# A change to a kernel

A Trainium2 kernel in raw Bass. Each change is traced through the code before it is run; then its result is given, and at the end why.

## The inputs

From the reference program:

~~~python
D_MODEL = 1024
BATCH = 1
SEQ = 512
DEPTH = 1
MIX_WIDTH = D_MODEL
MLSTM_WIDTH = MIX_WIDTH // 2
ATTN_WIDTH = MIX_WIDTH - MLSTM_WIDTH
MLSTM_HEADS = 4
MLSTM_HEAD_DIM = MLSTM_WIDTH // MLSTM_HEADS
MLSTM_QKV_BLOCK = 4
MLSTM_CONV = 5
MLSTM_CHUNK = 64
ATTN_HEAD_DIM = 64
ATTN_HEADS = ATTN_WIDTH // ATTN_HEAD_DIM
DILATED_PATTERNS = ((128, 1), (512, 4), (2048, 16))
ATTN_BLOCK = 64
REL_BUCKETS = 32
REL_MAX_DIST = 1024
N_EXPERTS = 16
EC_CAPACITY_FACTOR = 2
D_FF_EXPERT = 2 * D_MODEL
NORM_EPS = 1e-6
N_MOD = 6
PROJ_WIDTHS = (MLSTM_WIDTH, MLSTM_WIDTH, MLSTM_HEADS, MLSTM_HEADS, MLSTM_HEADS, MLSTM_HEADS,
               ATTN_WIDTH, ATTN_WIDTH, ATTN_WIDTH)
PROJ_TOTAL = sum(PROJ_WIDTHS)
DEPTH_2 = 2
N_META = 16
CHUNK = 128
PAD = (-N_META) % CHUNK
RET_HEADS = 4
RET_DK = 48
RET_DV = 96
RET_QK = RET_HEADS * RET_DK
RET_W = RET_HEADS * RET_DV
POOL_WINDOWS = (2, 4, 8, 16)
POOL_GROUP = 64
POOL_W = len(POOL_WINDOWS) * POOL_GROUP
FOX_HEADS = 6
FOX_DH = 64
def setup_inputs(seed=0):
    out = dict(first_inputs(seed))
    for name, value in second_inputs(seed + 1).items():
        if name != "x":
            out[name + "_2"] = value
    return out
def setup_inputs(seed=0):
    import zlib
    import numpy as np
    out = dict(_drawn_inputs(seed))
    spreads = {}
    factors = {'b_ada': 2.781,
     'norm1_g': 7.167,
     'conv_b': 5.921,
     'b_igate': 8.0,
     'mlstm_norm_g': 8.0,
     'mlstm_skip': 8.0,
     'q_norm_g': 8.0,
     'k_norm_g': 8.0,
     'rel_bias': 4.047,
     'norm2_g': 7.776,
     'b_router': 8.0,
     'ln_emb_g_2': 5.21,
     'ln_emb_b_2': 5.007,
     'ret_gn_g_2': 8.0,
     'ln1_g_2': 3.84,
     'ln1_b_2': 3.758,
     'ln2_g_2': 4.111,
     'ln2_b_2': 3.891}
    for name, (base, spread) in spreads.items():
        noise = np.random.default_rng([zlib.crc32(name.encode()), seed]).standard_normal(out[name].shape)
        drawn = base * np.exp(spread * noise) if base else spread * noise
        out[name] = jnp.asarray(drawn.astype(out[name].dtype))
    for name, factor in factors.items():
        out[name] = (out[name] * factor).astype(out[name].dtype)
    return out
~~~

## The kernel

This version passes the check below. Parts that the changes do not touch are left out, as marked.

~~~python
import math
from contextlib import ExitStack
import numpy as np
import concourse.bass as bass
from concourse import mybir
F32 = mybir.dt.float32
FR = mybir.dt.float32r
ALU = mybir.AluOpType
ACT = mybir.ActivationFunctionType
AX_X = mybir.AxisListType.X
P = 128
S = 512
D = 1024
KC = D // P
TT = S // P
# ... lines 16 to 21 stand in the diff
EPS1 = 1e-6
ROW_ADA, ROW_N1, ROW_C, ROW_N2, ROW_CW, ROW_CB, ROW_MG, ROW_SK, ROW_QG, ROW_KG = 0, 48, 56, 64, 72, 92, 96, 100, 104, 105
FIRST = 64
ROWS_A = 106
GROUP = 37
ROWS_B = 16 + 2 * GROUP
DIFFS = 2 * S - 1
ARENA = 24800
META = 16
L2 = S + META
LAYERS = 2
RH, RK, RV = 4, 48, 96
FH, FD = 6, 64
# ... lines 35 to 43 left out
class Plan:
    def __init__(self, stages, base=0):
        self.first, self.size, self.base, self.total = {}, {}, base, 0
        self.start = base
        for name, n in stages:
            assert name not in self.first
            self.first[name], self.size[name] = self.total, n
            self.total += n
    def layer(self, l):
        p = Plan([], self.base)
        p.first, p.size, p.total = self.first, self.size, self.total
        p.start = l * self.total + self.base
        return p
    def count(self, stage, i=None):
        return self.start + (self.first[stage] + (self.size[stage] if i is None else i + 1))
    def claim(self, pe, banks, freed, stage, i):
        n = self.first[stage] + i
        if self.base or n >= len(banks):
            pe.wait_ge(freed, self.start + (n + 1 - len(banks)))
        return banks[(n + (self.start if self.base else 0)) % len(banks)]
    def take(self, eng, banks, filled, stage, i):
        n = self.first[stage] + i
        eng.wait_ge(filled, self.start + (n + 1))
        return banks[(n + (self.start if self.base else 0)) % len(banks)]
def program(nc, a, out):
    with ExitStack() as ctx:
        def sb(name, shape):
            return ctx.enter_context(nc.sbuf_tensor(name, shape, F32))
        def sem(name):
            return ctx.enter_context(nc.semaphore(name))
# ... lines 74 to 77 left out
        with ExitStack() as names:
            ring = names.enter_context(nc.sbuf_tensor("ring", [P, NSLOT, SLOT], F32))
            arena = names.enter_context(nc.sbuf_tensor("arena", [P, ARENA], F32))
        with ExitStack() as names:
            ring_r = names.enter_context(nc.sbuf_tensor("ring_r", [P, NSLOT, SLOT], F32))
            first_r = names.enter_context(nc.sbuf_tensor("first_r", [P, KC * S], F32))
        with ExitStack() as names:
            names.enter_context(nc.sbuf_tensor("ring_room", [P, NSLOT, SLOT], F32))
            arena_r = names.enter_context(nc.sbuf_tensor("arena_r", [P, ARENA], F32))
        with ExitStack() as names:
            wring = names.enter_context(nc.sbuf_tensor("wring", [P, NSLOT2, SLOT2], F32))
# ... lines 89 to 96 left out
        hT = region(R0, KC * S, "p (c t) -> p c t", c=KC)
# ... lines 98 to 104 left out
        xT = region(R3, KC * S, "p (c t) -> p c t", c=KC)
# ... lines 106 to 117 left out
        gates = region(R4 + 2816, 5 * S, "p (k t) -> p k t", k=5)
# ... lines 119 to 127 left out
        E = region(R3 + 12304, 2 * 2 * S, "p (a d t) -> p a d t", a=2, d=2)
# ... lines 129 to 133 left out
        shared = sb("shared", [P, 2176])
        def share(start, n, pattern=None, rows=P, **kw):
            part = shared[0:rows, start:start + n]
            return part.rearrange(pattern, **kw) if pattern else part
# ... lines 138 to 144 stand in the diff
        mu, rstd = share(0, L2), share(528, L2)
        negc = share(1056, L2, rows=FH)
        pwL = share(1584, 2 * P, "p (c d) -> p c d", c=2)
        rotm, tri = share(1840, P), share(1968, P)
# ... lines 149 to 153 left out
        colsA = sb("colsA", [P, ROWS_A])
        colsB = sb("colsB", [P, ROWS_B])
# ... lines 156 to 160 left out
        bgate = sb("bgate", [40, 2])
# ... lines 162 to 170 left out
        bvec = arena[0:AH, R3 + 6144 + 0:R3 + 6144 + DIFFS]
# ... lines 172 to 174 left out
        def first_mods():
            return [(name, 1) for name in ("modrow0", "modrow1", "modcol0", "modrow2", "modcol1", "modrow3", "modcol2", "modcol3")]
        def attention_stages():
            for u in range(AU + 2):
# ... lines 179 to 183 left out
                    yield f"aout{u - 2}", 1
                if u in MOD_ROW_AT:
                    yield f"modrow{MOD_ROW_AT[u]}", 1
                if u - 1 in MOD_ROW_AT:
# ... lines 188 to 194 stand in the diff
        A = Plan([("ms1p", 1), ("ms1", 1)] + [st for t in range(TT) for st in [(f"av{t}", 1), (f"ss{t}", 1)]] + [(f"ss{c}", 1) for c in range(4, 8)]
                 + [("sigo", MH), ("probT", AU), ("yaT", 4), ("qkm", 2 * MH)] + [(f"rows{h}", 2) for h in range(MH)]
                 + [("ms2p", 1), ("ms2", 1), ("h2tok", 2 * TT)])
        v_filled, v_freed = sem("v_filled"), sem("v_freed")
# ... lines 199 to 207 left out
        asq_done, qk_normed, gneg_done = sem("asq_done"), sem("qk_normed"), sem("gneg_done")
        bvec_out, hankel_in, hankel_used = sem("bvec_out"), sem("hankel_in"), sem("hankel_used")
        qz_done, logits_done, prob_done = sem("qz_done"), sem("logits_done"), sem("prob_done")
        factor_done, factor_cut, weight_done = sem("factor_done"), sem("factor_cut"), sem("weight_done")
# ... lines 212 to 218 stand in the diff
        w_ada = a["w_ada"][0].rearrange("(c p) n -> p c n", p=P)
        w_out = a["w_out"][0].rearrange("(c p) n -> p c n", p=P)
        Q_W, K_W, V_W, XM_W, O_W = range(5)
        IN_COLS = (1040, 1552, 2064, 0, 512)
        def row_used(i):
            return v_filled, V.count(f"modrow{i}")
        q_used, k_used, v_used = (v_filled, V.count("aqT")), (v_filled, V.count("akT")), (a_filled, A.count(f"av{TT - 1}"))
        xm_used, o_used = (v_filled, V.count("xm")), (a_filled, A.count("sigo"))
        LOADS = [*((f"ada{i}", 3 + i, None) for i in range(4)), ("in0", 7, None), ("in1", 4, row_used(1)), ("in2", 6, row_used(3)),
                 ("in3", 8, q_used), ("in4", 5, k_used), ("ada4", 7, v_used), ("ada5", 7, row_used(4)), ("ada6", 4, xm_used), ("ada7", 8, xm_used),
                 ("ada11", 7, row_used(5)), ("out0", 4, row_used(6)), ("out1", 8, row_used(7)), ("ada8", 3, o_used), ("ada9", 5, o_used), ("ada10", 6, o_used)]
        SLOT_OF = {name: place % NSLOT for name, place, _ in LOADS}
        NTH = {name: sum(place % NSLOT == SLOT_OF[name] for _, place, _ in LOADS[:n + 1]) for n, (name, _, _) in enumerate(LOADS)}
        PRE = [sum(place % NSLOT == k for _, place, _ in LOADS) for k in range(NSLOT)]
        HIGH_SLOT = [place % NSLOT for place in (8, 5, 7, 4, 6)]
# ... lines 234 to 378 left out
        AE = Plan(moments("E"), base=A.count("h2tok"))
# ... lines 380 to 392 left out
        UNITS = in_units + [[("w_out_2", 256 * i, 256, 0)] for i in range(4)]
# ... lines 394 to 410 left out
        def unit_part(l, n, high, of=wring_r):
            words = unit_rows(n) * sum(cols for _, _, cols, _ in UNITS[n])
            return of[:, unit_slot(l, n), HALF2 * high:HALF2 * high + words]
# ... lines 414 to 426 left out
        w_high, w_low, h_low = sem("w_high"), sem("w_low"), sem("h_low")
# ... lines 428 to 441 left out
        def _(sp):
            sp.dma_start(xtok, a["x"][0].rearrange("(t p) d -> p t d", p=P)).then_inc(x_in, 16)
            for name, _, free in LOADS:
                if free is not None:
                    sp.wait_ge(*free)
                sp.dma_start(chunks(ring[:, SLOT_OF[name], :]), load_source(name)).then_inc(loaded[SLOT_OF[name]], 16)
            for j in range(6):
# ... lines 449 to 451 left out
                sp.wait_ge(v_filled, (V.count("modrow11"), V.count("mix"), V.count("mix", 3), V.count("mix", 3), V.count("mix"), V.count("mix"))[j])
# ... lines 453 to 467 left out
            def layer_unit(l, n):
                slot, at = unit_slot(l, n), 0
# ... lines 470 to 480 left out
                for name, col, cols, row in UNITS[n]:
                    step = a[name].shape[2]
                    src = bass.AP(a[name].tensor, l * a[name].shape[1] * step + row * step + col, [[step, P], [P * step, rows], [1, cols]])
                    sp.dma_start(unit_view(l, n, False, wring)[:, :, at:at + cols], src).then_inc(loaded2[slot], 16)
# ... lines 485 to 494 left out
        def _(pool):
# ... lines 496 to 507 left out
                               base=3, pattern=[[4, 32]], channel_multiplier=-1).then_inc(pool_const, 1)
            for i, nm in enumerate(("w_q_blk", "w_k_blk", "w_v_blk")):
                pool.dma_start(wraw[:, i, :, :], a[nm][0].rearrange("(h g) i j -> (g i) h j", h=MH)).then_inc(wraw_in, 16)
            pool.wait_ge(dve_const, 9)
            pool.wait_ge(wgate_in, 16)
# ... lines 513 to 526 stand in the diff
            pool.wait_ge(bvec_out, 16)
            load_hankel(0)
            input_low(XM_W)
            input_low(O_W)
            for h in range(AH):
                if h >= 1:
                    pool.wait_ge(v_filled, V.count(f"toep{h - 1}"))
                    load_hankel(h)
                i, k = h // 4, h % 2
                at, words = SLOT_OF[f"out{i}"], slice(2048 * k, 2048 * k + 2048)
                src, high, low = ring[:, at, words], ring_r[:, OUT_HIGH_SLOT[i], words], ring_r[:, at, words]
                if h % 4 < 2:
                    pool.wait_ge(loaded[at], 16 * NTH[f"out{i}"])
                    pool.wait_ge(*OUT_HIGH_FREE[i])
                    pool.tensor_copy(high.bitcast(FR), src).then_inc(out_high, 1)
                else:
                    pool.wait_ge(out_high, 2 * i + 2)
                    pool.tensor_tensor(low.bitcast(FR), src, high, ALU.subtract).then_inc(out_low, 1)
# ... lines 545 to 563 left out
            pool.wait_ge(v_freed, V.count("rankE"))
# ... lines 565 to 572 left out
            for n in range(3):
                pool.wait_ge(w_high, n + 1)
                pool.tensor_tensor(unit_part(0, n, False).bitcast(FR), unit_part(0, n, False, wring), unit_part(0, n, True), ALU.subtract).then_inc(w_low, 1)
# ... lines 576 to 585 left out
            for l in range(LAYERS):
# ... lines 587 to 597 left out
                def mean(rows, c, s, last=False):
                    link(pool.tensor_tensor(s[rows, PADW:2 * PADW], s[rows, PADW:2 * PADW], wcorr[rows, c, :], ALU.mult))
                    link(pool.tensor_scalar(s[rows, PADW:W_], s[rows, PADW:W_], winv[rows, c:c + 1], None, ALU.mult))
                    minus = pool.tensor_tensor(sumA[rows, c, PADW:W_], s[rows, PADW:W_], upad[rows, c, PADW:W_], ALU.subtract)
# ... lines 602 to 605 left out
                low, high, full = slice(0, 64), slice(64, 128), slice(0, 128)
                link(pool.tensor_tensor(sumA[:, :, 1:W_], upad[:, :, 1:W_], upad[:, :, 0:W_ - 1], ALU.add))
                link(pool.tensor_tensor(sumB[high, 3:W_], sumA[high, 0, 3:W_], sumA[high, 0, 1:W_ - 2], ALU.add))
                mean(low, 0, sumA[:, 0, :])
                mean(high, 0, sumB)
                link(pool.tensor_tensor(sumB[:, 3:W_], sumA[:, 1, 3:W_], sumA[:, 1, 1:W_ - 2], ALU.add))
                link(pool.tensor_tensor(sumA[:, 1, 7:W_], sumB[:, 7:W_], sumB[:, 3:W_ - 4], ALU.add))
                link(pool.tensor_tensor(sumB[high, 15:W_], sumA[high, 1, 15:W_], sumA[high, 1, 7:W_ - 8], ALU.add))
                mean(low, 1, sumA[:, 1, :])
                mean(high, 1, sumB, last=True)
                pool.wait_ge(pooled, l + 1)
# ... lines 617 to 625 stand in the diff
            def vec(rows, r, ap, n):
                act.dma_start(rows[r:r + n, :], ap.rearrange("(r p) -> r p", p=P)).then_inc(vecA_in if rows is rowsA and r < FIRST else vecB_in, 16)
            vec(rowsA, ROW_C, a["c"][0], 8)
            vec(rowsA, ROW_ADA, a["b_ada"][0], 48)
            vec(rowsA, ROW_N1, a["norm1_g"][0], 8)
            act.dma_start(wgate_rows, w_in[:, :, 1024:1040]).then_inc(wgate_in, 16)
            act.wait_ge(dve_const, 9)
            for k, nm in enumerate(("b_igate", "b_fgate")):
                for q in range(2):
                    act.dma_start(bgate[32 * q:32 * q + 8, k:k + 1], a[nm][0].rearrange("d (h o) -> (d h) o", o=1)).then_inc(gate_in, 16)
            def take(stage, i=0):
                return A.take(act, abank, a_filled, stage, i)
            act.wait_ge(v_freed, V.count("colsA"))
            act.activation(cs[:], colsA[:, ROW_C:ROW_C + 8], ACT.Silu).then_inc(silu_c, 1)
            for c in range(KC):
                act.wait_ge(v_freed, V.count("xT", c))
                act.activation(sq[:, c, :], xT[:, c, :], ACT.Square).then_inc(sq_done, 1)
# ... lines 643 to 645 left out
            def input_high(i):
                at = SLOT_OF[f"in{i}"]
                act.wait_ge(loaded[at], 16 * NTH[f"in{i}"])
                if HIGH_FREE[i] is not None:
                    act.wait_ge(*HIGH_FREE[i])
                act.activation(ring_r[:, HIGH_SLOT[i], :].bitcast(FR), ring[:, at, :], ACT.Copy).then_inc(in_high, 1)
# ... lines 652 to 669 left out
            act.dma_start(btab, a["const_buckets"]).then_inc(bias_in, 16)
            input_high(Q_W)
            act.dma_start(x_d, arena[:, R3:R3 + 4096]).then_inc(x_stored, 16)
            for c in range(KC):
# ... lines 674 to 680 stand in the diff
            act.activation(tmp, tmp, ACT.Exp, scale=-1.0).then_inc(act_step, 1)
            act.wait_ge(act_step, 2)
            act.activation(tmp, tmp, ACT.Ln, bias=1.0).then_inc(logf_part, 1)
            input_high(V_W)
            def square_qk(c):
                act.wait_ge(v_freed, V.count("aqT" if c < 4 else "akT", c % 4))
                if c >= 4:
                    act.wait_ge(qk_scaled, c - 3)
# ... lines 689 to 705 left out
            act.activation(gates[0:40, 4, :], gates[0:40, 4, :], ACT.Exp, scale=-1.0).then_inc(expm_done, 1)
            for u in range(AU + 1):
# ... lines 708 to 713 left out
                if u >= 1:
                    v = u - 1
                    b = take("probT", v)
                    if v >= 2:
                        act.wait_ge(v_filled, V.count(f"aout{v - 2}"))
                    act.activation(probT[:, v % 2, :], b[:, :], ACT.Copy).then_inc(a_freed, 1)
            for c in range(4):
                b = take("yaT", c)
                act.activation(y_hi[:, 4 + c, :].bitcast(FR), b[:, :], ACT.Copy).then_inc(y_high, 1)
# ... lines 723 to 731 left out
            for h in range(MH):
                for jt in range(TT):
                    u = h * TT + jt
                    for d in range(2):
# ... lines 736 to 738 left out
                        elif u >= 2:
                            act.wait_ge(v_freed, V.count(f"score{(u - 2) // TT}", (u - 2) % TT))
# ... lines 741 to 753 left out
            for h in range(MH):
                for t in range(TT):
                    act.wait_ge(v_freed, V.count(f"hout{h}", 2 * t + 1))
# ... lines 757 to 763 left out
            for h in range(MH):
                act.wait_ge(ym_done, h + 1)
                act.activation(y_hi[:, h, :].bitcast(FR), yT[:, h, :], ACT.Copy).then_inc(y_high, 1)
            act.dma_start(wrout[:], a["w_router"][0].rearrange("(c p) e -> p c e", p=P)).then_inc(rout_in, 16)
            act.dma_start(brout[:], a["b_router"]).then_inc(rout_in, 16)
            for c in range(KC):
                act.wait_ge(v_freed, V.count("mix", c))
# ... lines 771 to 774 left out
            for c in range(KC):
                act.wait_ge(h2_scaled, c + 1)
# ... lines 777 to 791 left out
            with act.Fori(0, NE) as e:
                for g in range(2):
                    act.wait_ge(gu_done, 8 * e + 4)
                    act.activation(sg[:, g, :], G_BANK[g][:, :], ACT.Silu).then_inc(silu_done, 1)
                    if g == 0:
                        act.wait_ge(selT_done, e + 1)
                        act.activation(selT_r.bitcast(FR), SELT_BANK[:, :], ACT.Copy).then_inc(selT_copied, 1)
# ... lines 799 to 805 left out
                for i in range(2):
                    act.wait_ge(gate_copied, e + 1)
                    act.activation(ye_hi[:, 512 * i:512 * i + 512].bitcast(FR), Y_BANK[i][:, :], ACT.Copy, scale=slot_gate[:, 0:1]).then_inc(ye_high, 1)
# ... lines 809 to 830 left out
            def weights_high(l, n):
# ... lines 832 to 834 left out
                act.activation(unit_part(l, n, True).bitcast(FR), unit_part(l, n, False, wring), ACT.Copy).then_inc(w_high, 1)
# ... lines 836 to 844 left out
            for l in range(LAYERS):
                VLl, ALl = VL.layer(l), AL.layer(l)
                def take(stage, i=0):
                    return ALl.take(act, apair, a_filled, stage, i)
                def mix_high(c):
                    act.activation(mix_hi[:, c, :].bitcast(FR), mixT[:, c, :], ACT.Copy).then_inc(m_high, 1)
# ... lines 851 to 918 left out
                def heads_out(pr):
                    act.wait_ge(fo_filled, FP * l + pr + 1)
                    act.activation(mix_hi[:, 5 + pr, 0:S].bitcast(FR), abank[3][:, :], ACT.Copy).then_inc(m_high, 1)
                    act.wait_ge(turnM_filled, (FU + 1) * (FP * l + pr + 1))
                    act.activation(mix_hi[:, 5 + pr, S:L2].bitcast(FR), abank[2][:, 2 * P:2 * P + META], ACT.Copy).then_inc(m_high, 1)
# ... lines 924 to 940 left out
                act.wait_ge(w_high, LU * l + OP_U + 4)
# ... lines 942 to 949 left out
                def hidden_high(g, n):
                    act.wait_ge(v_freed, VLl.count(f"fu{g}", n))
                    act.activation(hid_hi[:, n, 0:S if last else L2].bitcast(FR), hidden[:, n, 0:S if last else L2], ACT.Copy).then_inc(hid_high, 1)
# ... lines 953 to 970 left out
        def _(dve):
# ... lines 972 to 976 left out
            def take(stage, i=0):
                return V.take(dve, vbank, v_filled, stage, i)
# ... lines 979 to 982 left out
            dve.memset(wgate[:], 0.0).then_inc(dve_const, 1)
            dve.memset(bgate[:], 0.0).then_inc(dve_const, 1)
# ... lines 985 to 989 left out
            for c in range(KC):
                dve.tensor_copy(xT[:, c, :], take("xT", c)[:, :]).then_inc(v_freed, 1)
            dve.tensor_copy(colsA[:, 0:FIRST], take("colsA")[:, 0:FIRST]).then_inc(v_freed, 1)
            dve.wait_ge(silu_c, 1)
            dve.tensor_copy(cs32[:], cs[:].rearrange("p (c o) -> p c o", o=1).broadcast_to([P, KC, 32])).then_inc(cs_ready, 1)
            def mod_row(i):
                b = take(f"modrow{i}")
                if i >= 2:
                    dve.wait_ge(v_filled, V.count(f"modcol{i - 2 if i < 4 else i - 1}"))
                dve.tensor_copy(mod_buffer(i), b[:, :]).then_inc(v_freed, 1)
            def mod_col(i):
                f = slice(4 * i, 4 * i + 4)
                dve.tensor_tensor(mod[:, f], take(f"modcol{i}")[:, 0:4], colsA[:, f], ALU.add).then_inc(v_freed, 1)
# ... lines 1003 to 1008 left out
            def normed_rows(c):
                dve.tensor_tensor(hT[:, c, :], xT[:, c, :], rms1[:], ALU.mult).then_inc(h_normed, 1)
# ... lines 1011 to 1019 left out
            dve.wait_ge(v_freed, V.count("modcol3"))
            dve.wait_ge(h_normed, KC)
            link(dve.scalar_tensor_tensor(g1s[:], mod[:, 8:16], 1.0, colsA[:, ROW_N1:ROW_N1 + 8], ALU.add, ALU.mult))
            def stream_low(c):
                dve.wait_ge(h_high, c + 1)
                dve.wait_ge(h_used, c + 1)
# ... lines 1026 to 1037 stand in the diff
            for c in range(4):
                dve.tensor_copy(ak[:, c, :], take("akT", c)[:, :]).then_inc(v_freed, 1)
            dve.tensor_copy(colsA[:, FIRST:ROWS_A], take("colsA2")[:, FIRST:ROWS_A]).then_inc(v_freed, 1)
            dve.tensor_copy(colsB[:], take("colsB")[:, 0:ROWS_B]).then_inc(v_freed, 1)
            for i in range(3):
                lo, hi = 400 * i, min(400 * i + 400, DIFFS)
                dve.tensor_copy(bvec[:, lo:hi], take("bvec", i)[0:AH, 0:hi - lo]).then_inc(v_freed, 1)
            dve.wait_ge(logf_part, 1)
            link(dve.scalar_tensor_tensor(gates[0:40, 1, :], gates[0:40, 1, :], 0.0, gates[0:40, 2, :], ALU.min, ALU.subtract))
            dve.memset(gates[0:40, 3, :], 0.0)
            dve.memset(gates[0:40, 4, :], 0.0)
            dve.memset(negM[:], 0.0)
            link(dve.memset(gates[0:40, 2, :], 1.0))
            for q, way in ((0, 1), (32, -1)):
                rows = slice(q, q + 8)
                Bc = gates[rows, 4, ::way]
                link(dve.tensor_tensor_scan(Bc, gates[rows, 2, ::way], gates[rows, 1, ::way], 0.0, ALU.mult, ALU.add))
            for q, way in ((0, 1), (32, -1)):
                rows = slice(q, q + 8)
                link(dve.tensor_tensor(gates[rows, 3, :], gates[rows, 0, :], gates[rows, 4, :], ALU.subtract))
                link(dve.tensor_tensor_scan(negM[rows, ::way], gates[rows, 3, ::way], gates[rows, 3, ::way], 0.0, ALU.max, ALU.max))
                link(dve.tensor_tensor(gates[rows, 4, :], gates[rows, 4, :], negM[rows, :], ALU.add))
                dve.tensor_scalar(negM[rows, :], negM[rows, :], -1.0, None, ALU.mult).then_inc(m_done, 1)
            link(dve.tensor_scalar(qg8[:], colsA[:, ROW_QG:ROW_QG + 1], 1.0 / math.sqrt(AD), None, ALU.mult))
            for c in range(8):
# ... lines 1063 to 1066 left out
                dve.scalar_tensor_tensor(x_, x_, g_, asq[:, c % 4, :], ALU.mult, ALU.mult).then_inc(qk_scaled, 1)
                if c >= 4:
                    dve.tensor_copy(xm[:, c - 4, 2:S + 2], take("xm", c - 4)[:, :]).then_inc(v_freed, 1)
                if c == 7:
                    dve.wait_ge(qk_scaled, 8)
# ... lines 1072 to 1074 left out
            dve.wait_ge(v_freed, V.count("gcol"))
# ... lines 1076 to 1079 left out
            for u in range(AU + 2):
                if u < AU:
                    h, qt = divmod(u, TT)
                    if qt == 0:
                        if h >= 2:
                            dve.wait_ge(v_filled, V.count(f"logits{u - TT - 1}"))
# ... lines 1086 to 1089 left out
                        dve.wait_ge(v_freed, V.count(f"toep{h}"))
# ... lines 1091 to 1097 left out
                    dve.wait_ge(v_freed, V.count(f"logits{u}"))
# ... lines 1099 to 1109 left out
            for c in range(4):
                dve.wait_ge(y_high, c + 1)
                dve.tensor_tensor(f_lo[:, 4 + c, :].bitcast(FR), A.take(dve, abank, a_filled, "yaT", c)[:, :], y_hi[:, 4 + c, :], ALU.subtract).then_inc(a_freed, 1)
# ... lines 1113 to 1132 left out
            for h in range(MH):
# ... lines 1134 to 1141 left out
                for t in range(TT):
# ... lines 1143 to 1152 left out
                    dve.wait_ge(v_freed, V.count(f"hout{h}", 2 * t))
                    dve.scalar_tensor_tensor(hn, vpsum[:, k + 1, 0:MD], den[:, 1, 1:2], hn, ALU.mult, ALU.add).then_inc(v_freed, 1)
                    dve.wait_ge(v_freed, V.count(f"hout{h}", 2 * t + 1))
# ... lines 1156 to 1161 left out
            def output_low(h):
                dve.wait_ge(y_high, 4 + h + 1)
                dve.tensor_tensor(f_lo[:, h, :].bitcast(FR), yT[:, h, :], y_hi[:, h, :], ALU.subtract).then_inc(y_low, 1)
            for h in range(MH):
                link(dve.tensor_scalar(xc[:, h, :], xc[:, h, :], colsA[:, ROW_SK + h:ROW_SK + h + 1], None, ALU.mult))
                b = take("ymT", h)
                dve.scalar_tensor_tensor(yT[:, h, :], b[:, :], colsA[:, ROW_MG + h:ROW_MG + h + 1], xc[:, h, :],
                                         ALU.mult, ALU.add).then_inc(v_freed, 1)
                dve.wait_ge(v_freed, V.count("ymT", h))
# ... lines 1171 to 1175 left out
            for c in range(KC):
                dve.scalar_tensor_tensor(x2[:, c, :], take("mix", c)[:, :], mod[:, 16 + c:17 + c], xre[:, c, :],
                                         ALU.mult, ALU.add).then_inc(v_freed, 1)
# ... lines 1179 to 1181 left out
            for c in range(KC):
                dve.scalar_tensor_tensor(h2T[:, c, :], x2[:, c, :], g2s[:, c:c + 1], rms1[:], ALU.mult, ALU.mult).then_inc(h2_scaled, 1)
            for t in range(TT):
                dve.tensor_copy(rlog[:, t, :], take("route", t)[:, 0:NE]).then_inc(v_freed, 1)
            dve.wait_ge(v_freed, V.count("route"))
# ... lines 1187 to 1189 left out
            dve.tensor_tensor(rlog[:], rlog[:], by_token(rst[:, 0, :], NE), ALU.subtract).then_inc(rexp_ready, 1)
# ... lines 1191 to 1197 left out
            dve.wait_ge(v_freed, V.count("affE"))
# ... lines 1199 to 1206 left out
            dve.wait_ge(v_freed, V.count("rankE"))
# ... lines 1208 to 1240 left out
            def norm(plan, k, src, gain, n, bias=None, whole=False):
# ... lines 1242 to 1247 left out
                def stream_low(c):
                    dve.wait_ge(normed, KC * n + c + 1)
                    dve.scalar_tensor_tensor(h_lo[:, c, 0:w].bitcast(FR), H[:, c, 0:w], bias[:, c:c + 1], h_hi[:, c, 0:w],
                                             ALU.add, ALU.subtract).then_inc(h_low, 1)
# ... lines 1252 to 1291 left out
            for l in range(LAYERS):
                VLl, ALl = VL.layer(l), AL.layer(l)
                def take(stage, i=0):
                    return VLl.take(dve, vpair, v_filled, stage, i)
# ... lines 1296 to 1301 left out
                def mix_low(c):
                    dve.wait_ge(m_high, MIXES * l + c + 1)
                    dve.tensor_tensor(mix_lo[:, c, :].bitcast(FR), mixT[:, c, :], mix_hi[:, c, :], ALU.subtract).then_inc(m_low, 1)
                if l == 0:
                    dve.wait_ge(const2_in, 16 * 5)
                for j in range(4):
# ... lines 1308 to 1313 left out
                    if j < 2:
                        for s in range(2):
                            rows = slice(64 * s, 64 * s + 64)
                            dve.tensor_tensor(qzr[rows, 2 * j + s, :], rtmp[rows, 0, :], raw_j[rows, :], ALU.add).then_inc(rot_done, 1)
                    else:
                        dve.tensor_tensor(kr[:, j - 2, :], rtmp[:, 0, :], raw_j, ALU.add).then_inc(rot_done, 1)
# ... lines 1320 to 1323 left out
                dve.tensor_tensor(f_in, vf[:, :, FH * FD:VF_W], bfb[:, l, :].rearrange("p (o h) -> p o h", o=1).broadcast_to([P, 5, FH]), ALU.add).then_inc(f_sum, 1)
                weights_low(l, 7)
                dve.wait_ge(f_ln, 3 * (l + 1))
                dve.scalar_tensor_tensor(fst[:, 2, :], fst[:, 0, :], 0.0, fst[:, 1, :], ALU.min, ALU.subtract).then_inc(f_log, 1)
# ... lines 1328 to 1348 left out
                dve.tensor_tensor(groups20, groups20, by_group(gst[:, 0, :]), ALU.subtract).then_inc(o_centered, 1)
# ... lines 1350 to 1363 left out
                def heads_out(pr):
                    dve.wait_ge(m_high, MIXES * l + 5 + 2 * pr + 1)
                    dve.tensor_tensor(mix_lo[:, 5 + pr, 0:S].bitcast(FR), abank[3][:, :], mix_hi[:, 5 + pr, 0:S], ALU.subtract).then_inc(fo_freed, 1)
                    dve.wait_ge(m_high, MIXES * l + 5 + 2 * pr + 2)
                    dve.tensor_tensor(mix_lo[:, 5 + pr, S:L2].bitcast(FR), abank[2][:, 2 * P:2 * P + META], mix_hi[:, 5 + pr, S:L2], ALU.subtract).then_inc(turnM_freed, 1)
                for u, (pr, i) in enumerate(FOX):
# ... lines 1370 to 1378 left out
                    for e in range(2):
                        dve.wait_ge(fprob_done, 2 * (len(FOX) * l + u) + e + 1)
                        at = 2 * (u % 2) + e
                        link2(dve.reciprocal(ast[0:n, at, 3:4], ast[0:n, at, 2:3]))
                        x = flog[0:n, u % 2, e, 0:w]
                        dve.tensor_scalar(x, x, ast[0:n, at, 3:4], None, ALU.mult).then_inc(fnorm_done, 1)
# ... lines 1385 to 1391 left out
                for m in range(KC):
                    residual(m)
                    dve.scalar_tensor_tensor(cols(X[:, m, :], last), cols(X[:, m, :], last), ALPHA, bank(take("op", m), last),
                                             ALU.mult, ALU.add).then_inc(v_freed, 1)
                    if m in (5, 6):
                        dve.wait_ge(w_low, LU * l + OP_U + 4)
# ... lines 1398 to 1400 left out
                def hidden_low(g, n):
                    dve.wait_ge(hid_high, FC * l + HALF_F * g + n + 1)
                    dve.tensor_tensor(hid_lo[:, n, 0:w].bitcast(FR), hidden[:, n, 0:w], hid_hi[:, n, 0:w], ALU.subtract).then_inc(hid_low, 1)
                for g in range(2):
# ... lines 1405 to 1412 left out
                    for m in range(KC):
# ... lines 1414 to 1417 left out
                        if g == 0:
                            dve.scalar_tensor_tensor(x, x, ALPHA, bank(b, last), ALU.mult, ALU.add).then_inc(v_freed, 1)
                        else:
                            dve.tensor_tensor(x, x, bank(b, last), ALU.add).then_inc(v_freed, 1)
# ... lines 1422 to 1431 left out
        def _(pe):
            def vclaim(stage, i=0):
                return V.claim(pe, vbank, v_freed, stage, i)
            def aclaim(stage, i=0):
                return A.claim(pe, abank, a_freed, stage, i)
            def weights(name):
                pe.wait_ge(loaded[SLOT_OF[name]], 16 * NTH[name])
# ... lines 1439 to 1447 left out
            pe.transpose(vclaim("colsA")[:, 0:FIRST], rowsA[0:FIRST, :], ident[0:FIRST, 0:FIRST]).then_inc(v_filled, 1)
# ... lines 1449 to 1455 left out
            def mod_col(i):
                b = vclaim(f"modcol{i}")
                pe.wait_ge(v_freed, V.count(f"modrow{i}"))
# ... lines 1459 to 1477 left out
            def terms1(w, x, c, m):
                cols = slice(P * m, P * m + P)
                return ((w[0][:, c, cols], x[0][:, c, :]), (w[0][:, c, cols], x[1][:, c, :]), (w[1][:, c, cols], x[0][:, c, :]))
            def dense(b, w, x, m, done):
                for c in range(KC):
                    for i, (w_, x_) in enumerate(terms1(w, x, c, m)):
                        last = pe.matmul(b[:, :], w_.bitcast(FR), x_.bitcast(FR), start=c == 0 and i == 0, stop=c == KC - 1 and i == 2)
                last.then_inc(done, 1)
            def dense_by_chunk(banks, w, x, done, ready, order):
                for c in order:
                    ready(c)
                    for m, b in enumerate(banks):
                        for i, (w_, x_) in enumerate(terms1(w, x, c, m)):
                            last = pe.matmul(b[:, :], w_.bitcast(FR), x_.bitcast(FR), start=c == order[0] and i == 0, stop=c == order[-1] and i == 2)
# ... lines 1492 to 1513 stand in the diff
            w = inputs(K_W)
            for m in range(4):
                dense(vclaim("akT", m), w, stream, m, v_filled)
            pe.wait_ge(vecB_in, 16 * (1 + TAPS + 3 + 4 + 2 + 12))
            pe.transpose(vclaim("colsA2")[:, FIRST:ROWS_A], rowsA[FIRST:ROWS_A, :], ident[FIRST:ROWS_A, FIRST:ROWS_A]).then_inc(v_filled, 1)
            pe.transpose(vclaim("colsB")[:, 0:ROWS_B], rowsB[:], ident[0:ROWS_B, 0:ROWS_B]).then_inc(v_filled, 1)
            pe.wait_ge(bias_in, 48)
            for i in range(3):
                lo, hi = 400 * i, min(400 * i + 400, DIFFS)
                pe.matmul(vclaim("bvec", i)[0:AH, 0:hi - lo], bval[:], btab[:, lo:hi], start=True, stop=True).then_inc(v_filled, 1)
            w = inputs(V_W)
            for t in range(TT):
                b = aclaim(f"av{t}")
                for c in range(KC):
                    for i, (x, w_) in enumerate(((f_hi, w[0]), (f_lo, w[0]), (f_hi, w[1]))):
                        last = pe.matmul(b[:, :], x[:, c, t * P:t * P + P].bitcast(FR), w_[:, c, :].bitcast(FR), start=c == 0 and i == 0, stop=c == KC - 1 and i == 2)
# ... lines 1530 to 1532 left out
            for m in range(MH):
                dense(vclaim("xm", m), w, stream, m, v_filled)
# ... lines 1535 to 1579 left out
            pe.wait_ge(v_freed, V.count(f"aout{AU - 1}"))
# ... lines 1581 to 1595 left out
            for h in range(MH):
# ... lines 1597 to 1605 left out
                for t in range(TT):
                    for d in range(2):
# ... lines 1608 to 1611 left out
                        else:
                            pe.wait_ge(v_freed, V.count(f"score{h}", max(tiles)))
                        for jt in tiles:
                            at = (t - jt if d == 0 else t) * P
# ... lines 1616 to 1668 left out
            pe.wait_ge(v_freed, V.count("rankE"))
# ... lines 1670 to 1680 left out
            def up(e, j, banks):
                for r in range(4):
                    w = expert_weights(e, j + r)
                    for c in range(2):
                        for g in range(2):
                            for blk in range(2):
                                at = DFE * c + 1024 * g + 512 * blk
# ... lines 1688 to 1777 left out
            banks = first_moments(AE, "E", X0, x0sq, 0, embedded)
            last_moments(AE, "E", banks, X0, x0sq, 0, embedded)
            for l in range(LAYERS):
                VLl, ALl = VL.layer(l), AL.layer(l)
                def vclaim(stage, i=0):
                    return VLl.claim(pe, vpair, v_freed, stage, i)
# ... lines 1784 to 1856 left out
                def gate_sums():
# ... lines 1858 to 1861 left out
                    for t, x0, x1 in ((0, 0, P), (1, 0, P), (2, 0, P), (3, 0, P - META), (3, P - META, P)):
                        at = b[0:FH, META + P * t + x0:META + P * t + x1]
# ... lines 1864 to 1910 left out
                def scores(u):
# ... lines 1912 to 1914 left out
                    at = P * i
# ... lines 1916 to 1975 left out
                for m in range(KC):
# ... lines 1977 to 1984 left out
                    if m == 4:
                        banks = first_moments(ALl, 0, X, xsq, norm_index(l, 0), lambda c: pe.wait_ge(v_freed, VLl.count("op", c)), l == LAYERS - 1)
# ... lines 1987 to 1992 left out
                for g in range(2):
# ... lines 1994 to 1997 left out
                    for m in range(KC):
                        first = (lambda c: pe.wait_ge(hid_low, FC * l + HALF_F * g + c + 1)) if m == 0 else None
                        project(vclaim(f"dn{g}", m), weights(DOWN_U[g] + m), 0, hid_hi, hid_lo, first, end).then_inc(v_filled, 1)
                        if g == 1 and m == 4:
                            banks = first_moments(ALl, 1, X, xsq, norm_index(l, 1), lambda c: pe.wait_ge(v_freed, VLl.count("dn1", c)), end)
# ... lines 2003 to 2019 left out
    count = sum(((n % dil == 0) & (n // dil <= win // (2 * dil))).astype(np.int64) for win, dil in ((128, 1), (512, 4), (2048, 16)))
# ... lines 2021 to 2060 left out
~~~

## The check

Each version is built for the chip and then run in the instruction-level simulator with its race detector on. The run must end, and the outputs must be finite and agree with the reference within bounds. A version can fail by a data race, a semaphore race, a deadlock, NaN or inf, wrong values, a read of memory that it has not written, or a refusal by the build. The simulator fills memory that was never written with NaN and refuses most reads of bytes that still belong to an earlier tile.

## Change 1, to the kernel above

~~~diff
--- before.py
+++ after.py
@@ -16,6 +16,7 @@
 SLOT = 4096
 NSLOT = 6
 MH, MD = 4, 128
+GATE_AT, GATE_W = (0, 64), 104
 AH, AD = 8, 64
 TAPS = 5
 NE, CAP, DFE = 16, 64, 2048
@@ -138,7 +139,7 @@
         head_ones, flip = share(0, P), share(128, P)
         rowsA, rowsB = share(256, P, rows=ROWS_A), share(384, P, rows=ROWS_B)
         cs32 = share(512, KC * 32, "p (c o) -> p c o", c=KC)
-        wgate = share(768, KC * 80, "p (c k m) -> p c k m", c=KC, k=2)
+        wgate = share(768, KC * GATE_W, "p (c m) -> p c m", c=KC)
         gcol = share(1408, 320, "p (k r) -> p k r", r=40)
         gneg = share(1728, 160, "p (k r) -> p k r", r=40)
         wrout = share(1888, KC * NE, "p (c e) -> p c e", e=NE)
@@ -188,7 +189,7 @@
                     yield f"modcol{MOD_ROW_AT[u - 1]}", 1
         AU = AH * TT
         MOD_ROW_AT = {1 + 4 * k: 8 + k for k in range(4)}
-        V = Plan([("xT", KC), ("colsA", 1)] + first_mods() + [("gates", 2), ("aqT", 4), ("akT", 4), ("colsA2", 1), ("colsB", 1), ("bvec", 3),
+        V = Plan([("xT", KC), ("colsA", 1)] + first_mods() + [("gates", 1), ("gates_even", 1), ("aqT", 4), ("akT", 4), ("colsA2", 1), ("colsB", 1), ("bvec", 3),
                   ("xm", MH)] + mod_stages(4, 8) + [("gcol", 2)] + list(attention_stages())
                  + [("vm", TT)] + [st for h in range(MH) for st in [(f"score{h}", TT), (f"hout{h}", 2 * TT)]]
                  + [("ymT", MH), ("mix", KC), ("route", TT), ("affE", 1), ("rankE", 1)])
@@ -212,7 +213,7 @@
         hsq_done, hrms_done, hnorm_done, ym_done = sem("hsq_done"), sem("hrms_done"), sem("hnorm_done"), sem("ym_done")
         out_sem = sem("out_sem")
         h_high, h_low1, in_high, in_low = sem("h_high"), sem("h_low1"), sem("in_high"), sem("in_low")
-        h_used, qk_scaled, h_normed, wgate_in, wgate_done, h2_scaled = sem("h_used"), sem("qk_scaled"), sem("h_normed"), sem("wgate_in"), sem("wgate_done"), sem("h2_scaled")
+        h_used, qk_scaled, h_normed, wgate_in, wgate_done, gate_out, q_low, h2_scaled = sem("h_used"), sem("qk_scaled"), sem("h_normed"), sem("wgate_in"), sem("wgate_done"), sem("gate_out"), sem("q_low"), sem("h2_scaled")
         wgate_rows = arena[:, 24336:24336 + KC * 16].rearrange("p (c n) -> p c n", c=KC)
         y_high, y_low, out_high, out_low = sem("y_high"), sem("y_low"), sem("out_high"), sem("out_low")
         w_in = a["w_in"][0].rearrange("(c p) n -> p c n", p=P)
@@ -513,14 +514,17 @@
             for k in range(2):
                 for q in range(2):
                     for d in range(2):
-                        pool.tensor_copy(wgate[:, :, k, 32 * q + 4 * d:32 * q + 4 * d + 4], wgate_rows[:, :, 8 * d + 4 * k:8 * d + 4 * k + 4]).then_inc(wgate_done, 1)
+                        at = GATE_AT[k] + 32 * q + 4 * d
+                        pool.tensor_copy(wgate[:, :, at:at + 4], wgate_rows[:, :, 8 * d + 4 * k:8 * d + 4 * k + 4]).then_inc(wgate_done, 1)
             def input_low(i):
                 pool.wait_ge(in_high, i + 1)
                 k = SLOT_OF[f"in{i}"]
-                pool.tensor_tensor(ring_r[:, k, :].bitcast(FR), ring[:, k, :], ring_r[:, HIGH_SLOT[i], :], ALU.subtract).then_inc(in_low, 1)
+                for j in range(4):
+                    words = slice(1024 * j, 1024 * j + 1024)
+                    pool.tensor_tensor(ring_r[:, k, words].bitcast(FR), ring[:, k, words], ring_r[:, HIGH_SLOT[i], words], ALU.subtract).then_inc(in_low, 1)
             def load_hankel(h):
                 pool.dma_start(hankel[:, 0, 0:896], bass.AP(bvec_d.tensor, bvec_d.offset + h * DIFFS, [[1, P], [1, 896]])).then_inc(hankel_in, 16)
-            for i in (Q_W, K_W, V_W):
+            for i in (K_W, V_W):
                 input_low(i)
             pool.wait_ge(v_freed, V.count("bvec"))
             pool.dma_start(bvec_d, bvec).then_inc(bvec_out, 16)
@@ -617,9 +621,14 @@
                 for n in range(OP_U + 1, OP_U + 4):
                     pool.wait_ge(w_low, LU * l + n)
                     pool.wait_ge(loaded2[unit_slot(l, n)], 16 * unit_loads(l, n))
-                    pool.tensor_copy(unit_part(l, n, True).bitcast(FR), unit_part(l, n, False, wring)).then_inc(w_high, 1)
+                    pieces = [slice(512 * j, 512 * j + 512) for j in range(4)]
+                    for piece in pieces:
+                        cut = pool.tensor_copy(unit_part(l, n, True)[:, piece].bitcast(FR), unit_part(l, n, False, wring)[:, piece])
+                    cut.then_inc(w_high, 1)
                     pool.wait_ge(w_high, LU * l + n + 1)
-                    pool.tensor_tensor(unit_part(l, n, False).bitcast(FR), unit_part(l, n, False, wring), unit_part(l, n, True), ALU.subtract).then_inc(w_low, 1)
+                    for piece in pieces:
+                        cut = pool.tensor_tensor(unit_part(l, n, False)[:, piece].bitcast(FR), unit_part(l, n, False, wring)[:, piece], unit_part(l, n, True)[:, piece], ALU.subtract)
+                    cut.then_inc(w_low, 1)
                 pool.wait_ge(w_low, LU * l + OP_U + 4)
         @block.scalar
         def _(act):
@@ -674,7 +683,7 @@
                 act.wait_ge(h_done, c + 1)
                 act.activation(f_hi[:, c, :].bitcast(FR), hT[:, c, :], ACT.Copy).then_inc(h_high, 1)
             input_high(K_W)
-            act.wait_ge(v_freed, V.count("gates"))
+            act.wait_ge(v_freed, V.count("gates_even"))
             tmp = gates[0:40, 2, :]
             act.activation(tmp, gates[0:40, 1, :], ACT.Abs).then_inc(act_step, 1)
             act.wait_ge(act_step, 1)
@@ -1026,12 +1035,21 @@
                 dve.tensor_tensor(f_lo[:, c, :].bitcast(FR), hT[:, c, :], f_hi[:, c, :], ALU.subtract).then_inc(h_low1, 1)
             for c in range(KC):
                 dve.tensor_scalar(hT[:, c, :], hT[:, c, :], g1s[:, c:c + 1], mod[:, c:c + 1], ALU.mult, ALU.add).then_inc(h_done, 1)
-                if c >= 1:
-                    stream_low(c - 1)
+            at = SLOT_OF[f"in{Q_W}"]
+            dve.wait_ge(in_high, Q_W + 1)
+            for k in range(2):
+                words = slice(2048 * k, 2048 * k + 2048)
+                dve.tensor_tensor(ring_r[:, at, words].bitcast(FR), ring[:, at, words], ring_r[:, HIGH_SLOT[Q_W], words], ALU.subtract).then_inc(q_low, 1)
+            for c in range(KC):
+                stream_low(c)
             dve.wait_ge(gate_in, 16 * 4)
-            for k in range(2):
-                dve.tensor_scalar(gates[0:40, k, :], take("gates", k)[0:40, :], bgate[:, k:k + 1], None, ALU.add).then_inc(v_freed, 1)
-            stream_low(KC - 1)
+            b = take("gates")
+            dve.tensor_scalar(gates[0:40, 0, :], b[0:40, :], bgate[:, 0:1], None, ALU.add).then_inc(gate_out, 1)
+            dve.tensor_copy(gates[0:40, 1, :], b[GATE_AT[1]:GATE_AT[1] + 40, :]).then_inc(gate_out, 1)
+            dve.wait_ge(gate_out, 2)
+            dve.tensor_scalar(gates[0:40, 1, :], gates[0:40, 1, :], bgate[:, 1:2], None, ALU.add).then_inc(v_freed, 1)
+            take("gates_even")
+            dve.nop().then_inc(v_freed, 1)
             dve.wait_ge(x_stored, 16)
             for c in range(4):
                 dve.tensor_copy(aq[:, c, :], take("aqT", c)[:, :]).then_inc(v_freed, 1)
@@ -1492,22 +1510,23 @@
                         if c == order[-1]:
                             last.then_inc(done, 1)
             def inputs(i):
-                pe.wait_ge(in_low, i + 1)
+                if i == Q_W:
+                    pe.wait_ge(q_low, 2)
+                else:
+                    pe.wait_ge(in_low, 4 * i)
                 return chunks(ring_r[:, HIGH_SLOT[i], :]), chunks(ring_r[:, SLOT_OF[f"in{i}"], :])
             def square_sum(c):
                 pe.wait_ge(asq_done, c + 1)
                 pe.matmul(aclaim(f"ss{c}")[:, :], head_ones[:], asq[:, c % 4, :], start=True, stop=True).then_inc(a_filled, 1)
             stream = (f_hi, f_lo)
             pe.wait_ge(wgate_done, 8)
-            banks = [vclaim("gates", k) for k in range(2)]
+            b = vclaim("gates")
             for c in range(KC):
                 pe.wait_ge(h_done, c + 1)
-                for k in range(2):
-                    last = pe.matmul(banks[k][0:40, :], wgate[:, c, k, :], hT[:, c, :], start=c == 0, stop=c == KC - 1)
-                    if c == KC - 1 and k == 0:
-                        last.then_inc(v_filled, 1)
-                last.then_inc(h_used, 1)
+                pe.matmul(b[0:GATE_W, :], wgate[:, c, :], hT[:, c, :], start=c == 0, stop=c == KC - 1).then_inc(h_used, 1)
             pe.wait_ge(h_used, KC)
+            pe.nop().then_inc(v_filled, 1)
+            vclaim("gates_even")
             pe.nop().then_inc(v_filled, 1)
             w = inputs(Q_W)
             dense_by_chunk([vclaim("aqT", m) for m in range(4)], w, stream, v_filled, lambda c: pe.wait_ge(h_low1, c + 1), range(KC))
~~~

### Trace

1. The diff, hunk by hunk.
- `GATE_AT, GATE_W = (0, 64), 104` are new constants.
- `wgate` goes from 640 to 832 words at `shared` 768.
- `V` turns `("gates", 2)` into `gates` and `gates_even`, one count each.
- Semaphores `gate_out` and `q_low` are added.
- Pool: `wgate` copies use flat columns, `input_low` makes four pieces with four `in_low` increments, and Q_W leaves Pool.
- Pool, second program: the split of three `w_out_2` units goes in four 512-word pieces, with one increment per pass.
- ACT waits for `V.count("gates_even")`.
- DVE: the Q_W subtraction in two halves on `q_low`, all `stream_low` calls after it, then the gates from one bank and a `nop`.
- PE: new `inputs` waits, one 104-column gate matmul per chunk, two nops.

2. Does the larger `wgate` meet a neighbour? It covers words 768 to 1599; `gcol` covers 1408 to 1727, so 192 words are now shared. The readers of `wgate` are the eight gate matmuls, the writers the DVE memset and the Pool copies. Stage `gcol` stands after `bvec`, `xm` and mod stages in `V`, so data from its banks can be taken only after PE increments `v_filled` that far. The Trainium skill's TensorE page states that matmuls complete in program order, so those increments follow the gate matmuls. The lines that write `gcol` are left out, but its source stage orders them. `gneg` starts at 1728, clear; `cs32` ends at 768.

3. Are all 104 columns of `wgate` written? `dve.memset(wgate[:], 0.0)` covers the flat view. Pool waits `dve_const` 9, then writes k=0 at 0, 4, 32, 36 and k=1 at 64, 68, 96, 100, four columns each; the last ends at 104. Eight copies, and PE waits `wgate_done` 8. Sources 0, 8, 4, 12 in `wgate_rows` are as before. Columns 40 to 63 and both inner gaps stay zero, so every PSUM row 0 to 103 is defined.

4. The gate matmul: `b[0:GATE_W, :]` is 104 partitions by 512 fp32, one bank; start at c=0, stop at c=7. Each increments `h_used`, eight in all, as before. `pe.wait_ge(h_used, KC)` before the first nop means that `v_filled` for `gates` is raised after the matmuls finish. The nop itself would be no completion signal, and that wait supplies one. The second nop follows a claim whose wait is already satisfied by earlier freed stages.

5. Counts in `V`: `xT` 0 to 7, `colsA` 8, eight mods 9 to 16, `gates` 17, `gates_even` 18, `aqT` 19 to 22. The totals are unchanged, so later bank choices are unchanged. The number of `vbank` entries is left out; with four, `gates` has bank 1, `aqT` 0 to 3 get banks 3, 0, 1, 2 and wait for `v_freed` 16, 17, 18, 19.

6. DVE on the gates: `take("gates")` waits for `v_filled` 18. The bias add reads `b[0:40]`; the copy reads `b[64:104]` into `gates[0:40, 1, :]`. Partition 64 is a quadrant start, and 40 rows end at 104. Only one tensor input comes from PSUM. The biased add then has `gates` and `bgate` both starting at partition 0. The read after write on row 1 is closed by `dve.wait_ge(gate_out, 2)`, which both earlier writes raise on completion.

7. The DVE nop: `take("gates_even")` then `dve.nop().then_inc(v_freed, 1)`. Can the nop count before the in-place add finishes? By the PSUM page of the Trainium skill a nop waits only for dispatch of earlier instructions, so `v_freed` may go from 17 to 18 by the nop. ACT waits for 19, which needs both increments, so its read of row 1 is safe. PE's claim of the third `aqT` bank waits for 18 and could be met by the nop; but the readers of that bank finished before `gate_out` 2, and the add touches only SBUF. Data are safe either way. What remains is an ambiguity of which increment meets 18: harmful only if the detector treats the nop as unordered with the add on the same engine. That is possible, not shown.

8. Q_W low: `in0` is place 7, slot 1; `HIGH_SLOT[0]` is slot 2. DVE waits `in_high` 1, then writes words 0 to 2047 and 2048 to 4095 of slot 1 in place, with FR output, two `q_low` increments. PE waits `q_low` 2 for Q_W. The waits for the others: K_W 4, V_W 8, XM_W 12, O_W 16. Pool produces four each in the order K, V, XM, O: 4, 8, 12, 16. Pieces 1024 times four cover 4096. They agree; other printed lines do not wait on `in_low`.

9. Does the moved subtraction make a cycle? DVE raises all eight `h_done` first, then waits for `in_high` 1. ACT runs `input_high(Q_W)` before its `f_hi` loop; `in0` has free `None` in `LOADS`. The value of `HIGH_FREE[0]` is left out, but this wait precedes the `f_hi` loop in either version. Then `stream_low(c)` needs `h_high` from ACT and `h_used` from PE, both depending only on `h_done` and the setup. PE reaches `inputs(Q_W)` after raising `h_used` 8, and DVE frees the gates without needing `aqT`. No cycle.

10. Reuse of slot 1: `ada4` waits `v_used`, well behind the Q products. The V_W high copy into slot 1 is guarded by `HIGH_FREE[2]`, a line left out and unchanged; the Q products still come after `q_low`, so a guard on them still covers the new writer.

11. The `w_out_2` split: 256 columns, and eight 128-row chunks by the indices of `mix_hi` (up to 5 plus 2), give 2048 words; four pieces of 512 cover them. Only the last piece increments. The skill describes each Pool core as strict FIFO, and completion needs all eight cores, so the last completion covers the earlier pieces. The wait `w_high` LU*l+n+1 stands between the copies and the subtractions, and each subtraction overwrites exactly its own source. The following `w_low` counts are unchanged.

12. ACT's new wait for `gates_even` covers both rows; `gates` row 0 was complete by `gate_out` 2. The later DVE scan lines read rows 0 and 1 after these points. Two more semaphores are added; the total is not printable from these lines.

13. Weighing: no certain fault emerges. The riskiest new access is the reuse of the gate bank by the third `aqT` stage, closed for data by `dve.wait_ge(gate_out, 2)`. The overlap of `wgate` with `gcol` is closed by the order of PE stages. The remaining doubt is the DVE nop on `v_freed`, a possible semaphore complaint. The forecast is a pass.

Verdict before the run: it passes the check (chance of passing: 71 in 100).

### Result

The version failed with a semaphore race.

~~~text
SemaphoreRace: PE (I-5544) waits for semaphore $101 v_freed >= 18, which can be met by DVE (I-2793) (incremented it to 18) and also by DVE (I-2795) (incremented it to 19): on hardware the wait may pass after either.
~~~

## Trying a fix

Step 7 found this fault. DVE I-2793 is the biased add taking v_freed to 18; I-2795 is `dve.nop()` taking it to 19; PE I-5544 is the claim waiting for 18. A wait on `V.count("gates")`, 18, must separate add and nop.

~~~diff
--- before.py
+++ after.py
@@ -1050,4 +1050,5 @@
             dve.tensor_scalar(gates[0:40, 1, :], gates[0:40, 1, :], bgate[:, 1:2], None, ALU.add).then_inc(v_freed, 1)
             take("gates_even")
+            dve.wait_ge(v_freed, V.count("gates"))
             dve.nop().then_inc(v_freed, 1)
             dve.wait_ge(x_stored, 16)
~~~

The count for `gates` is 8 + 1 + 8 + 1 = 18, so only the add completes the new DVE wait, and the nop's step to 19 is ordered after the increment that PE counts. No total changes, and the wait depends only on an earlier DVE instruction, so no cycle arises. The paired PE nops on `v_filled` run in sequencer order. What remains is a later fault hidden by this one, likely around the left-out writers of `gcol`. Chance of passing: 85 in 100.

The patched version passed the check.

The run confirms that the wait between the add and the nop removes the reported race; the patched version was not run on a chip. The patch cures the fault, giving up only the nop's early issue. "PE I-5544 is the claim" rests on the left-out bank count. "must" is too strong: the add could raise `gate_out` to 3, with a wait for 3 before two nops on `v_freed`.

## Why change 1 failed

The Trainium skill's PSUM page gives the rule: the sequencer runs a nop once earlier instructions are dispatched, not completed. A shared queue therefore does not order the nop's increment after that of the add. An increment that a wait did not count is safe when it is ordered after the wait or after the increments that the wait counted. The nop's was ordered after neither.

Before the change, both gate increments of `v_freed` were carried by `tensor_scalar` instructions on DVE, which is strict FIFO, and no nop stood among them.

By the code, a chip would likely not be harmed (not run): the bank reads finish before `dve.wait_ge(gate_out, 2)` passes, and ACT waits for both increments.

The trace in hindsight. Step 7 found the fault and then dropped it. It wrote that "`v_freed` may go from 17 to 18 by the nop" and that PE's claim "could be met by the nop", then called this harmful "only if the detector treats the nop as unordered with the add on the same engine". Step 13 kept it as "a possible semaphore complaint" and forecast a pass.

The assumption was that safe data would settle the case, or that sharing DVE's queue might order the two increments. The check names a semaphore race separately from a data race, so safe data do not settle it. The dispatch rule quoted in step 7 itself denies the order. No DVE wait on `v_freed` stood between the add and the nop, while PE puts `pe.wait_ge(h_used, KC)` before its own nops.

Steps 4 and 5 hold on the printed lines, apart from the bank count that step 5 assumes. The `wgate` and `gcol` overlap of step 2 also stands in the patched version, which passed.

To carry over. When a nop is added to raise a counting semaphore, look for a wait on the lower count, and check that the nop's increment is ordered after that wait or after the engine instruction's increment that it counts, for instance by waiting first for that instruction to complete. If it is ordered after neither, the wait can be met by either increment, even if the data are safe.
